# A change to a kernel

A Trainium2 kernel in raw Bass. Each change is traced through the code before it is run; then its result is given, and at the end why.

## The inputs

From the reference program:

~~~python
D_MODEL = 1024
BATCH = 1
SEQ = 512
DEPTH = 2
CHUNK = 64
Q_BLOCK = 128
EPS = 1e-6
ML_HEADS = 4
ML_HD = 256
ML_W = ML_HEADS * ML_HD
ML_CONV = 4
GLA_HEADS = 4
GLA_DK = 64
GLA_DV = 128
GLA_WK = GLA_HEADS * GLA_DK
GLA_W = GLA_HEADS * GLA_DV
GLA_RANK = 16
GLA_TAU = 16.0
DSA_HEADS = 4
DSA_HD = 128
DSA_W = DSA_HEADS * DSA_HD
IDX_HEADS = 8
IDX_DIM = 64
TOPK_MAX = 256
REL_BUCKETS = 32
REL_MAX_DIST = 128
D_MIX = ML_W + GLA_W + DSA_W
COLUMN_LAYOUT = (
    ('ml_q', ML_W), ('ml_k', ML_W), ('ml_v', ML_W), ('ml_o', ML_W), ('ml_z', ML_W),
    ('ml_i', ML_HEADS), ('ml_f', ML_HEADS),
    ('gla_q', GLA_WK), ('gla_k', GLA_WK), ('gla_v', GLA_W), ('gla_a', GLA_RANK), ('gla_r', GLA_W),
    ('dsa_q', DSA_W), ('dsa_k', DSA_W), ('dsa_v', DSA_W), ('dsa_z', DSA_W),
    ('idx_q', IDX_HEADS * IDX_DIM), ('idx_k', IDX_DIM), ('idx_w', IDX_HEADS),
)
N_IN = sum(width for _, width in COLUMN_LAYOUT)
DEPTH_2 = 1
RWKV_HEAD_DIM = 64
DECAY_LORA = 64
N_DIR = 2
def setup_inputs(seed=0):
    out = dict(first_inputs(seed))
    for name, value in second_inputs(seed + 1).items():
        if name != "x":
            out[name + "_2"] = value
    return out
def setup_inputs(seed=0):
    import zlib
    import numpy as np
    out = dict(_drawn_inputs(seed))
    spreads = {}
    factors = {'ml_conv_b': 6.492,
     'ml_b_i': 64.0,
     'ml_norm_g': 3.843,
     'gla_b_a': 8.0,
     'gla_norm_g': 6.122,
     'dsa_q_g': 8.0,
     'dsa_k_g': 8.0,
     'rel_bias': 5.349,
     'rwkv_w2_2': 22.35,
     'rwkv_a2_2': 8.0,
     'rwkv_k_k_2': 16.924,
     'rwkv_k_a_2': 3.056,
     'rwkv_ln_w_2': 15.224,
     'rwkv_ln_b_2': 64.0,
     'da_lq2_2': 3.403,
     'da_lk2_2': 6.97,
     'da_subln_w_2': 12.445,
     'norm_ple_2': 200.0,
     'da_lq1_2': 3.726,
     'da_lk1_2': 3.182,
     'norm_ffn_2': 3.507,
     'rwkv_r_k_2': 3.645}
    for name, (base, spread) in spreads.items():
        noise = np.random.default_rng([zlib.crc32(name.encode()), seed]).standard_normal(out[name].shape)
        drawn = base * np.exp(spread * noise) if base else spread * noise
        out[name] = jnp.asarray(drawn.astype(out[name].dtype))
    for name, factor in factors.items():
        out[name] = (out[name] * factor).astype(out[name].dtype)
    return out
~~~

## The kernel

This version passes the check below. Parts that the changes do not touch are left out, as marked.

~~~python
from contextlib import ExitStack, contextmanager
import math
import concourse.bass as bass
from concourse import mybir
F32 = mybir.dt.float32
F32R = mybir.dt.float32r
ALU = mybir.AluOpType
ACT = mybir.ActivationFunctionType
AX_X = mybir.AxisListType.X
P = 128
S = 512
T = S // P
D = 1024
KD = D // P
DEPTH = 2
CHUNK = 64
PER_HEADS = 4
NCH = S // CHUNK
# ... lines 19 to 25 left out
ML_H, ML_T = 4, 8
# ... lines 27 to 57 left out
class Chain:
    def __init__(self, eng, sem):
        self.eng, self.sem, self.n = eng, sem, 0
    def op(self, ins):
        self.n += 1
        ins.then_inc(self.sem, 1)
    def wait(self):
        self.eng.wait_ge(self.sem, self.n)
# ... lines 66 to 92 left out
def turns(n):
    for _ in range(n):
        yield
def later(side, granules):
    def shift(program, n):
        def shifted(eng, sem):
            yield from turns(n)
            yield from program(eng, sem)
        return shifted
    return Side(side.names, shift(side.tensor, 2 * granules), shift(side.scalar, granules), shift(side.vector, granules))
def product_stage(nc, m, weights, units, splits=(), all_first=False, side=None, banks=NB, norm=None, begun=None, ahead=(), late=(), held=(), stores=(), scaled=None):
# ... lines 104 to 112 left out
    bank, before, last_in = [], [], {}
# ... lines 114 to 119 left out
    total = list(weights) + list(ahead)
# ... lines 121 to 131 left out
    gain, squares, xn, loads = norm or (None, None, None, ())
# ... lines 133 to 191 left out
                                pe.wait_ge(sem["dve_evac"], of("dve", before[j] + 1))
# ... lines 193 to 333 left out
def copy_to(dst, scale=None):
# ... lines 335 to 346 left out
def features(src, dst, n, evac, **kw):
    return [unit(*[feature_job(src, P * j, **kw, **evac(dst(i + j))) for j in range(min(2, n - i))]) for i in range(0, n, 2)]
def tokens(src, dst, groups):
    return [unit(*[token_job(src, t, **copy_to(dst[:, t, g * 256:(g + 1) * 256])) for t in range(T)]) for g in range(groups)]
def head_norms(nc, m, items, width, post, rs, eps=None):
    with stage(nc, "sq_ready", "sum_ready", "log_ready", "rstd_ready", "tile_done", "dve_own") as (block, sem):
# ... lines 353 to 367 left out
        def _(pe):
            for i in range(len(items)):
                for n in range(g):
                    pe.wait_ge(sem["sq_ready"], i * g + n + 1)
                    last = pe.matmul(m.ps[:, i % 8, :], m.ones, m.tmp[:, (i % 2) * 2 + n, :], start=(n == 0), stop=(n == g - 1))
# ... lines 373 to 380 left out
def norm_side(m, name, items, width, post, squares, rs, bank, starts, ready):
    sq, total, log, rstd, own_n = (f"{name}_{n}" for n in ("sq", "sum", "log", "rstd", "own"))
# ... lines 383 to 420 left out
        own = Chain(dve, sem[own_n])
# ... lines 422 to 451 left out
def residual_side(m, name, bank, ends, counts, gain, xn, loads=0, keep=None):
    sq, taken, total, log, rstd, done, high, low = (f"{name}_{n}" for n in ("sq", "taken", "sum", "log", "rstd", "xn", "high", "low"))
# ... lines 454 to 467 left out
            act.wait_ge(sem["dve_evac"], counts[u] - 1 + k)
# ... lines 469 to 479 left out
    def last(act, sem):
# ... lines 481 to 523 left out
def scaled_side(m, name, bank, ends, counts, gain, xn):
    sq, taken, pair, total, log, rstd, done, high, low = (f"{name}_{n}" for n in ("sq", "taken", "pair", "sum", "log", "rstd", "xn", "high", "low"))
# ... lines 526 to 540 left out
                act.wait_ge(sem["dve_evac"], counts[u] - 1 + k)
# ... lines 542 to 557 left out
            dve.wait_ge(sem["dve_evac"], counts[u])
# ... lines 559 to 595 left out
                act.wait_ge(sem["dve_evac"], counts[u] - 1 + k)
# ... lines 597 to 609 left out
        own = Chain(dve, sem["embed_own"])
# ... lines 611 to 655 left out
def mlstm_gates(m, bank, jobs_before_qk, dve_base=0):
# ... lines 657 to 659 left out
        own = Chain(dve, sem["gates_dve"])
# ... lines 661 to 669 left out
        own.op(dve.scalar_tensor_tensor(out=lf, in0=zf, scalar=0.0, in1=lf, op0=ALU.min, op1=ALU.subtract))
# ... lines 671 to 674 left out
        own.op(dve.scalar_tensor_tensor(out=u, in0=m.gate_i, scalar=m.c1("b_i", 1)[0:ML_H, :], in1=F,
                                        op0=ALU.add, op1=ALU.subtract))
# ... lines 677 to 684 left out
        own = Chain(act, sem["gates_act"])
        yield from turns(4)
        act.wait_ge(sem["z_ready"], 1)
        own.op(act.activation(lf, ab, ACT.Exp, scale=-1.0))
        own.wait()
        act.activation(lf, lf, ACT.Ln, bias=1.0).then_inc(sem["log_ready"], 1)
        yield from turns(5)
        act.wait_ge(sem["u_ready"], 1)
        own.op(act.activation(em, em, ACT.Exp, scale=-1.0))
# ... lines 694 to 696 left out
            act.wait_ge(sem["dve_evac"], dve_base + i + 1)
# ... lines 698 to 701 left out
    def tensor(pe, sem):
# ... lines 703 to 705 left out
        for j in range(T):
            last = pe.matmul(m.ps[:, bank, j * ML_H:(j + 1) * ML_H], u[:, j * P:(j + 1) * P], m.ident[0:ML_H, 0:ML_H],
# ... lines 708 to 718 left out
        own = Chain(dve, sem["last_head"])
# ... lines 720 to 723 left out
def mlstm_stage(nc, m, ahead):
# ... lines 725 to 727 left out
    with stage(nc, "rows_ready", "qk_ready", "arg_ready", "exp_ready", "w_ready", "num_done", "pv_done", "num_copied", "den_read",
# ... lines 729 to 742 left out
        def _(pe):
            def scores(n):
# ... lines 745 to 747 left out
                for kk in range(2):
                    last = pe.matmul(m.ps[:, 1 + n % 2, 0:S - j * P], k[:, 2 * h + kk, j * P:(j + 1) * P],
# ... lines 750 to 786 left out
                act.activation(a, a, ACT.Exp, scale=-1.0).then_inc(sem["exp_ready"], 1)
# ... lines 788 to 818 left out
                dve.wait_ge(sem["exp_ready"], n + 1)
# ... lines 820 to 854 left out
            act.wait_ge(sem["dve_evac"], 2 * h + 2)
# ... lines 856 to 863 left out
        act.activation(rstd, rstd, ACT.Exp, scale=-0.5).then_inc(sem["ml_rstd"], 1)
# ... lines 865 to 951 left out
        own = Chain(dve, sem["gla_dve"])
# ... lines 953 to 1004 left out
        own = Chain(act, sem["gla_act"])
# ... lines 1006 to 1047 left out
        own.op(dve.scalar_tensor_tensor(out=x, in0=x, scalar=(qg if i < DSA_H else kg), in1=rstd, op0=ALU.mult, op1=ALU.mult))
# ... lines 1049 to 1055 left out
def index_side(m, banks, turn_bank, start, base=0):
# ... lines 1057 to 1086 left out
        own = Chain(dve, sem["idx_own"])
# ... lines 1088 to 1115 left out
        own = Chain(dve, sem["topk_own"])
# ... lines 1117 to 1135 left out
def dsa_side(m, banks):
    q, k, v, off = m.dsa_q, m.dsa_k, m.dsa_v, m.dsa_off
    sbank, tbank, obank = (m.ps[:, b, :] for b in banks)
    scale = 128 ** -0.5
# ... lines 1140 to 1171 left out
    def vector(dve, sem):
        own = Chain(dve, sem["dsa_own"])
        for g in range(N + 4):
            n = g - 2
            if 0 <= n < N:
                h, t = steps[n]
                w = (t + 1) * P
                dve.wait_ge(sem["exp_ready"], n + 1)
# ... lines 1180 to 1185 left out
            if g < N:
# ... lines 1187 to 1190 left out
                if g >= 2:
                    dve.wait_ge(sem["exp_ready"], g - 1)
# ... lines 1193 to 1206 left out
    def scalar(act, sem):
        for g in range(N + 3):
            n = g - 1
            if 0 <= n < N:
# ... lines 1211 to 1215 left out
                act.activation(m.tmp[:, 2 + n % 2, 0:w], m.tmp[:, n % 2, 0:w], ACT.Exp, bias=m.cols[:, 2 + n % 2:3 + n % 2],
                               accum_out=m.cols[:, 4 + n % 2:5 + n % 2]).then_inc(sem["exp_ready"], 1)
# ... lines 1218 to 1226 left out
    return Side(["qk_ready", "logits_ready", "neg_ready", "exp_ready", "prob_ready", "tr_ready", "tr_copied", "o_ready",
                 "o_taken", "dsa_own"], tensor, scalar, vector)
def shifted(m, i):
# ... lines 1230 to 1236 stand in the diff
            own.wait()
        o = m.rw_u[:, i, :]
        own.op(dve.tensor_scalar(o, ps, keep[:, i:i + 1], None, ALU.mult))
        own.wait()
        own.op(dve.scalar_tensor_tensor(out=o[:, 1:S], in0=ps[:, 0:S - 1], scalar=mp[:, i:i + 1], in1=o[:, 1:S],
                                        op0=ALU.mult, op1=ALU.add))
        own.wait()
        return dve.scalar_tensor_tensor(out=o[:, 0:S - 1], in0=ps[:, 1:S], scalar=mn[:, i:i + 1],
                                        in1=o[:, 0:S - 1], op0=ALU.mult, op1=ALU.add)
    return dict(dve=go)
def rwkv_keys_side(m, banks, base=0):
# ... lines 1248 to 1269 stand in the diff
        yield from turns(2)
        for i in range(4):
            act.wait_ge(sem["clamped"], i + 1)
            act.activation(m.tmp[:, i, :], m.tmp[:, i, :], ACT.Ln, scale=two20).then_inc(sem["keys_log"], 1)
# ... lines 1274 to 1295 stand in the diff
            for i in range(4):
# ... lines 1297 to 1303 stand in the diff
def every(mask):
# ... lines 1305 to 1311 stand in the diff
        mats = m.rw_mats[:, 8 * d:8 * d + 8, :]
        self.AT, self.BT, self.M, self.MT, self.MbT, self.MkT, self.L, self.T1 = (mats[:, n, :] for n in range(8))
        self.nPZ = mats[:, 0:2, :].rearrange("p a (t n) -> p (a t) n", n=P)
        self.keys = m.rw_keys[d]
        self.kap, self.bet, self.kha = (self.keys[:, n, :] for n in range(3))
        self.rho = [self.keys[:, 3 + n, :] for n in range(2)]
        self.kap_rho = [self.keys[:, 0:4 + n:3 + n, :] for n in range(2)]
# ... lines 1319 to 1324 stand in the diff
        self.g, self.h = m.rw_gh[d]
# ... lines 1326 to 1338 left out
def rwkv_stage(nc, m):
    ways = [Way(m, 0), Way(m, 1)]
    ch = chunked
    PER = 4
    names = ("at_ready", "bt_ready", "a_ready", "at_copied", "mb_masked", "bt_masked", "mk_masked", "bv_ready", "bv_copied",
             "lev_ready", "m_ready", "mt_ready", "t1_ready", "t1_copied", "x_ready", "xt_ready", "pz_ready", "pz_copied",
             "ry_ready", "ry_taken", "gh_ready", "gh_taken", "k_ready", "ex_ready", "exp_ready", "tok_ready")
# ... lines 1346 to 1352 stand in the diff
                return m.ps[:, w.bank + n, :]
            def within(w, banks, lhsT, rhs, cols):
                for t in range(T):
                    for p, hh in QUADS:
                        c = 2 * t + p
                        cs, at = slice(c * 64, c * 64 + 64), t * P
                        if cols == 2:
                            out = m.ps[HALF[p], w.bank + banks[hh], at:at + P].rearrange("p (a n) -> p a n", a=2)
                            ins = pe.matmul(out, lhsT[HALF[hh], cs], rhs[HALF[hh], :, cs], start=True, stop=True)
                        else:
                            ins = pe.matmul(m.ps[HALF[p], w.bank + banks[hh], at:at + 64], lhsT[HALF[hh], cs], rhs[HALF[hh], cs],
                                            start=True, stop=True)
                return ins
            def product(w, out, lhsT, rhs):
                for x in range(NCH):
                    cols = slice(64 * x, 64 * x + 64)
                    for p in range(2):
                        ins = pe.matmul(out[HALF[p], cols], lhsT[HALF[p], cols], rhs[HALF[p], cols], start=True, stop=True)
                return ins
            def lora(i, n):
# ... lines 1373 to 1379 stand in the diff
                w, x = ways[n % 2], n // 2
# ... lines 1381 to 1389 stand in the diff
                pe.wait_ge(sem["gh_taken1"], 2 * i + 2)
# ... lines 1391 to 1412 left out
            def beside(i, slot):
# ... lines 1414 to 1419 left out
                if i and slot < 6:
                    if slot == 0:
                        pe.wait_ge(sem["bv_copied1"], i + 1)
# ... lines 1423 to 1445 stand in the diff
                    for x in range(NCH):
                        cols, v = slice(64 * x, 64 * x + 64), i * P + 64 * (x // T)
# ... lines 1448 to 1508 left out
        def _(act):
            def sigmoids(i, n):
                w, x, y = ways[n % 2], ("w0", "a0")[n // 2], n // 2
                act.wait_ge(sem["side_ready"], side_before(i - 1) + n + 1)
# ... lines 1513 to 1519 stand in the diff
            def turned(i, n):
                w, x = ways[n % 2], n // 2
                act.wait_ge(sem["side_ready"], side_before(i) + (0 if i == PER - 1 else 4) + n + 1)
# ... lines 1523 to 1529 left out
            def beside(i, slot):
                if i + 1 < PER:
                    if slot < 4:
                        sigmoids(i + 1, slot)
                    if slot in (6, 7):
# ... lines 1535 to 1544 stand in the diff
                    at = m.ps[:, w.bank:w.bank + 2, :].rearrange("p a (t x n) -> p (a t) x n", x=2, n=64)
                    act.activation(ch(w.AT), at[:, :, 0, :], ACT.Copy).then_inc(sem[f"at_copied{w.d}"], 1)
                for w in ways:
# ... lines 1548 to 1573 left out
        def _(dve):
# ... lines 1575 to 1581 stand in the diff
                own.wait()
                if w.d == 0:
                    dve.tensor_tensor(w.sg, w.cum, w.sg, ALU.subtract).then_inc(sem["ex_ready0"], 1)
                else:
                    total = ch(w.cum)[:, :, CHUNK - 1:CHUNK].broadcast_to([P, NCH, CHUNK])
                    own.op(dve.tensor_tensor(ch(w.ex), total, ch(w.cum), ALU.subtract))
                    own.wait()
# ... lines 1589 to 1602 stand in the diff
                dve.tensor_tensor(w.rho[i % 2], m.rw_u[:, i, :], w.ex_in, ALU.mult).then_inc(sem[f"k_ready{w.d}"], 1)
                dve.tensor_tensor(w.kha, kd, w.ex_neg, ALU.mult).then_inc(sem[f"k_ready{w.d}"], 1)
# ... lines 1605 to 1611 stand in the diff
                for w in ways:
# ... lines 1613 to 1621 left out
            def beside(i, slot):
# ... lines 1623 to 1626 left out
                if i + 1 < PER:
                    if slot in (2, 3):
# ... lines 1629 to 1640 stand in the diff
                    dve.wait_ge(sem[f"at_copied{w.d}"], i + 1)
                    dve.tensor_tensor(ch(w.MbT), first[:, :, 1, :], every(w.incl), ALU.mult).then_inc(sem[f"mb_masked{w.d}"], 1)
                for w in ways:
                    second = m.ps[:, w.bank + 2:w.bank + 4, :].rearrange("p a (t x n) -> p (a t) x n", x=2, n=64)
                    dve.wait_ge(sem[f"bt_ready{w.d}"], i + 1)
                    dve.tensor_tensor(ch(w.BT), second[:, :, 0, :], every(w.strict), ALU.mult).then_inc(sem[f"bt_masked{w.d}"], 1)
                    dve.tensor_tensor(ch(w.MkT), second[:, :, 1, :], every(w.incl), ALU.mult).then_inc(sem[f"mk_masked{w.d}"], 1)
                for w in ways:
                    own.op(dve.tensor_tensor(ch(w.MT), ch(w.AT), every(w.lev[:, 0:64]), ALU.mult))
                    a = m.ps[:, w.bank:w.bank + 2, :].rearrange("p a (t x n) -> p (a t) x n", x=2, n=64)
                    dve.wait_ge(sem[f"a_ready{w.d}"], i + 1)
                    own.op(dve.tensor_tensor(ch(w.M), a[:, :, 0, :], every(w.levT[:, 0:64]), ALU.mult))
                for w in ways:
                    own.wait()
                    dve.tensor_tensor(ch(w.M), eye, ch(w.M), ALU.subtract).then_inc(sem[f"m_ready{w.d}"], 1)
                    dve.tensor_tensor(ch(w.MT), eye, ch(w.MT), ALU.subtract).then_inc(sem[f"mt_ready{w.d}"], 1)
                for n in range(1, LAST + 1):
                    beside(i, 2 * n - 2)
                    for w in ways:
                        if n < LAST:
                            dve.wait_ge(sem[f"x_ready{w.d}"], (LAST - 1) * i + n)
                            dve.wait_ge(sem[f"m_ready{w.d}"], LAST * i + n)
                            dve.tensor_tensor(w.M, w.M, m.ps[:, w.bank + 1, :], ALU.subtract).then_inc(sem[f"m_ready{w.d}"], 1)
                        dve.wait_ge(sem[f"xt_ready{w.d}"], LAST * i + n)
                        dve.wait_ge(sem[f"mt_ready{w.d}"], (LAST + 1) * i + n)
                        dve.tensor_tensor(w.MT, w.MT, m.ps[:, w.bank + 3, :], ALU.subtract).then_inc(sem[f"mt_ready{w.d}"], 1)
                    beside(i, 2 * n - 1)
                if i + 1 < PER:
                    dve.wait_ge(sem["tok_ready0"], 3 * i + 3)
                    dve.wait_ge(sem["tok_ready1"], 3 * i + 3)
                    for w in ways:
# ... lines 1672 to 1679 stand in the diff
                        dve.tensor_copy(y, both[:, 1, :, :, :]).then_inc(sem["ry_taken0"], 1)
# ... lines 1681 to 1683 left out
                for w in ways:
                    both = m.ps[:, w.bank:w.bank + 2, :].rearrange("q p (y t n) -> q y p t n", y=2, n=64)
                    g, h = (x.rearrange("q (p t n) -> q p t n", p=2, n=64) for x in (w.g, w.h))
                    eye4 = m.eye64.rearrange("q (p t n) -> q p t n", p=1, t=1).broadcast_to([P, 2, T, 64])
                    el = m.rw_el[:, i % 2, w.d, :].rearrange("q (t p n) -> q p t n", p=2, n=1).broadcast_to([P, 2, T, 64])
                    dve.wait_ge(sem[f"gh_ready{w.d}"], i + 1)
                    dve.tensor_tensor(g, both[:, 0, :, :, :], eye4, ALU.add).then_inc(sem[f"gh_taken{w.d}"], 1)
                    dve.tensor_tensor(h, both[:, 1, :, :, :], el, ALU.mult).then_inc(sem[f"gh_taken{w.d}"], 1)
def rwkv_finish_side(m, bank):
    ways = [Way(m, 0), Way(m, 1)]
    y, last = m.rw_y, PER_HEADS - 1
    work = m.rw_square
    small = m.ps[:, bank + 2, :]
    def tensor(pe, sem):
# ... lines 1698 to 1713 left out
        pe.wait_ge(sem["s_ready"], 2 * (NCH - 2))
# ... lines 1715 to 1731 left out
        for i in range(4):
            pe.wait_ge(sem["rk_ready"], i + 1)
# ... lines 1734 to 1745 stand in the diff
        yield
        for i in range(4):
            act.wait_ge(sem["var_ready"], i + 1)
            act.activation(m.tmp[:, i, :], m.ps[:, bank + i, :], ACT.Ln, scale=1.0 / 64, bias=m.gn_eps).then_inc(sem["var_log"], 1)
        act.wait_ge(sem["var_log"], 4)
        for i in range(4):
            act.activation(m.tmp[:, i, :], m.tmp[:, i, :], ACT.Exp, scale=-0.5).then_inc(sem["y_rstd"], 1)
        yield
    def vector(dve, sem):
        own = Chain(dve, sem["finish_own"])
# ... lines 1756 to 1769 left out
        dve.tensor_tensor(y[:, last, :], y[:, last, :], small, ALU.add).then_inc(sem["yi_taken"], 1)
# ... lines 1771 to 1774 left out
        for i in range(4):
            dve.wait_ge(sem["var_ready"], i + 1)
            dve.scalar_tensor_tensor(out=work[:, i, :], in0=m.rw_u[:, i, :], scalar=m.c2("r_k", 4)[:, i:i + 1],
                                     in1=m.rw_kds[:, i, :], op0=ALU.mult, op1=ALU.mult).then_inc(sem["rk_ready"], 1)
        for i in range(4):
            dve.wait_ge(sem["bonus_ready"], i + 1)
            dve.tensor_tensor(m.rw_kds[:, i, :], m.ps[:, bank + i, :], m.rw_u[:, 8 + i, :], ALU.mult).then_inc(sem["bonus_taken"], 1)
# ... lines 1782 to 1785 left out
        dve.wait_ge(sem["bonus_taken"], 4)
# ... lines 1787 to 1791 left out
        for i in range(4):
            dve.wait_ge(sem["gate_ready"], i + 1)
# ... lines 1794 to 1800 stand in the diff
    q, k, v = m.da_q, m.da_k, m.da_v
    scale = 64 ** -0.5
# ... lines 1803 to 1809 left out
    def tensor(pe, sem):
# ... lines 1811 to 1813 left out
        pe.wait_ge(sem["rw_done"], 4)
# ... lines 1815 to 1826 left out
        for g in range(END):
# ... lines 1828 to 1848 left out
            if g < N:
                h, t = steps[g]
                for c in range(2):
                    if g:
                        pe.wait_ge(sem["exp_ready"], 2 * g - 1 + c)
# ... lines 1854 to 1870 left out
                                   scale=scale, accum_out=m.cols[:, 20 + u % 4:21 + u % 4]).then_inc(sem["exp_ready"], 1)
# ... lines 1872 to 1892 left out
        own = Chain(dve, sem["diff_own"])
        dve.tensor_tensor(m.cols[0:64, 8:10], m.c2("lq", 2)[0:64, :], m.c2("lk", 2)[0:64, :], ALU.mult).then_inc(sem["lam_in"], 1)
        own.op(dve.tensor_scalar(gain, m.c2("subln", 1), 1.0 - LAMBDA0, None, ALU.mult))
        dve.wait_ge(sem["rw_done"], 4)
# ... lines 1897 to 1920 left out
                dve.wait_ge(sem["exp_ready"], 2 * n + 2)
# ... lines 1922 to 1977 left out
def build(nc, w_first, w_second, small1, small2, consts, rel, xT, pT, vec_scratch, out, tap=None):
    m = Memory()
    STAGES[0] = 0
    with ExitStack() as ctx:
# ... lines 1982 to 1998 left out
        arena = sb("arena", [P, ARENA, S])
        m.arena = arena
# ... lines 2001 to 2008 left out
        m.cols = sb("cols", [P, 32])
        base = sb("base", [P, 5 * P + 2 * S])
# ... lines 2011 to 2013 left out
        m.ps = ctx.enter_context(nc.psum_tensor("ps", [P, 8, S], F32))
        m.c1 = lambda n, w: small[:, C1[n]:C1[n] + w]
        m.c2 = lambda n, w: small[:, C2[n]:C2[n] + w]
        m.ident, m.ones, m.halves, m.causal = (base[:, n * P:(n + 1) * P] for n in range(4))
        m.chunk_incl_f = base[:, 4 * P:5 * P]
        m.reset, m.pick = (base[:, 5 * P + n * S:5 * P + (n + 1) * S] for n in range(2))
# ... lines 2020 to 2027 left out
        m.rows = arena[:, 38:44, :]
# ... lines 2029 to 2050 left out
        m.rw_u = arena[:, 15:30, :]
        m.rw_vtok, m.rw_kk, m.rw_kds = arena[:, 0:4, :], arena[:, 4:8, :], arena[:, 8:12, :]
# ... lines 2053 to 2055 left out
        m.rw_el = m.rw_masks[:, 1088:1120].rearrange("p (b d c) -> p b d c", b=2, d=2)
        m.rw_y = arena[:, 42:46, :]
        m.rw_work = work[:, 0:8, :]
        m.rw_mats = work[:, 0:16, :]
# ... lines 2060 to 2065 stand in the diff
        m.rw_gh = [[arena[:, 34 + d, :], arena[:, 36 + d, :]] for d in range(2)]
# ... lines 2067 to 2082 left out
        with stage(nc, "loaded", "vec_ready", "vec_copied", "vec_out", "toep_in", "flipped", "own", "zeroed") as (block, sem):
# ... lines 2084 to 2086 left out
                    sp.dma_start(m.xT[:, k, :], xT[k, :, :]).then_inc(sem["own"], 16)
# ... lines 2088 to 2095 left out
                sp.wait_ge(sem["own"], 16 * KD)
            @block.scalar
            def _(act):
                act.dma_start(base[:, 0:5 * P], consts[:, 0:5 * P]).then_inc(sem["loaded"], 16)
                act.dma_start(base[:, 5 * P:5 * P + 2 * S], consts[:, CC["reset"]:CC["reset"] + 2 * S]).then_inc(sem["loaded"], 16)
# ... lines 2101 to 2150 left out
        def second_and_next(layer, after, weights_after, gain, xn, loads, side_after, keep=None):
            cols = features(m.x, lambda i: arena[:, i, :], 8, copy_to)
            cols += tokens(m.x, m.dsa_v, 2)
            cols += features(m.x, lambda i: m.yT[:, 12 + i, :], 4, silu_to)
            cols += features(m.x, lambda i: m.yT[:, i, :], 8, lambda y: times(ACT.Sigmoid, y))
            cols += features(m.x, lambda i: arena[:, 20 + i, :], 4, copy_to)
            cols += tokens(m.x, m.gla_v, 2)
            qkv_jobs = count(cols, "act")
            cols += features(m.x, lambda i: m.yT[:, 8 + i, :], 4, silu_to)
            act_jobs = count(cols, "act")
            silu_gate = features(m.x, lambda i: m.yT[:, i, :], 8, lambda y: times(ACT.Silu, y))
            for u in silu_gate:
                u["banks"] = 2
            cols += silu_gate
            at, jobs, gated = granules(cols), sum(len(u["jobs"]) for u in cols), count(cols, "dve")
            outs = [unit(*[feature_job(m.y, P * j, **add_to(m.xT[:, f + j, :])) for j in range(2)], granules=4) for f in range(0, KD, 2)]
            for n, u in enumerate(outs):
                u["in"] = ((0, 1), (2, 3))[n % 2]
            outs[0]["by_tile"] = True
            outs[0]["needs"] = lambda tile: ("y_low", 1 + max(split_at.index(k) for k in range(tile + 1)))
            outs[1]["after"] = [("gla_out", GLA_H)]
            dsa = [(at - 8 + 2 * k if k < 3 else at + 1, [("o_taken", DSA_H)] + ([("read_done", NCH - 1)] if k == 3 else []), 12 + k) for k in range(4)]
            mixed = [(at - 6 + 2 * (k // 2), [("dve_evac", gated - 8 + k + 1)], k) for k in range(3)]
            mixed += [(at, [("dve_evac", gated - 8 + k + 1), ("mm_ready", jobs)], k) for k in range(3, 8)]
            mixed += [(at + 2, [("gla_out", k + 1)], 8 + k) for k in range(4)]
            items = sorted(dsa + mixed, key=lambda item: item[0])
            place_of = [*range(8), *range(12, 16), *range(8, 12)]
            split_at = [place_of[item[2]] for item in items]
            items = [(turn, ready, m.yT[:, k, :], *y_tiles[place_of[k]]) for turn, ready, k in items]
            end = at + granules(outs)
            ends = [at + 4 * n + 3 for n in range(4)]
            counts = [gated + 2 * n + 2 for n in range(4)]
            both = cols + outs
            after[0]["needs"] = lambda tile: ("next_low", tile + 1)
            after[0]["by_tile"] = True
            late = [(end - 8, ("gla_out", GLA_H), *loads[0])] + [(end + 4, ("mm_ready", jobs + KD), *load) for load in loads[1:]]
            residual, last = residual_side(m, "next", 7, ends, counts, gain, xn, loads=1, keep=keep)
            product_stage(nc, m, second_weights(layer) + weights_after, both + after, banks=4, begun=0, late=late, held=[last],
                          side=together(mlstm_last(m), topk_side(m), dsa_norms(m, 7, start=2, q_jobs=0),
                                        later(dsa_side(m, (4, 5, 6)), DSA_AT),
                                        mlstm_norm(m, 7, start=DSA_AT + 6),
                                        split_side("y", items),
                                        later(gla_side(m, (6, 7, 2, 3, 4, 5), qkv_jobs, act_jobs), GLA_AT),
                                        residual,
                                        later(side_after(count(both, "act"), count(both, "dve")), end)))
# ... lines 2196 to 2199 left out
        for layer in range(DEPTH - 1):
            mlstm_stage(nc, m, second_weights(layer)[:NRAW])
            units, weights = first_products(layer + 1)
            second_and_next(layer, units, weights, m.c1("norm_g", 8), m.normed, [small_in[layer + 1]], first_sides)
        def w2(first, n):
            return [w_second[i, :, g * GRAN:(g + 1) * GRAN] for i in range(first, first + n) for g in range(2)]
# ... lines 2206 to 2212 stand in the diff
                   (m.rope_sin, consts[:, CC["rope_sin"]:CC["rope_sin"] + S]),
# ... lines 2214 to 2217 left out
        def gated_add(f):
            total, g = m.da_gates[:, f, :], m.da_gates[:, 8 + f, :]
# ... lines 2220 to 2228 left out
        cols = features(m.x, lambda i: arena[:, i, :], 8, copy_to) + tokens(m.x, m.da_v, 2)
# ... lines 2230 to 2289 left out
def lay_out(inputs):
# ... lines 2291 to 2298 left out
    def rows(w, kt, lo, width):
# ... lines 2300 to 2309 left out
    first, small1 = [], []
# ... lines 2311 to 2391 left out
    put("reset", np.tile((np.arange(S) % CHUNK != 0)[None, :], (P, 1)))
# ... lines 2393 to 2426 left out
~~~

## The check

Each version is built for the chip and then run in the instruction-level simulator with its race detector on. The run must end, and the outputs must be finite and agree with the reference within bounds. A version can fail by a data race, a semaphore race, a deadlock, NaN or inf, wrong values, a read of memory that it has not written, or a refusal by the build. The simulator fills memory that was never written with NaN and refuses most reads of bytes that still belong to an earlier tile.

## Change 1, to the kernel above

~~~diff
--- before.py
+++ after.py
@@ -1230,7 +1230,7 @@
     mp, mn = m.c2("mu_prev", 15), m.c2("mu_next", 15)
     keep = m.cols[:, 8:23]
     def go(dve, ps, own):
-        if i == 0:
+        if i == 12:
             own.op(dve.tensor_tensor(keep, mp, mn, ALU.add))
             own.wait()
             own.op(dve.tensor_scalar(keep, keep, -1.0, 1.0, ALU.mult, ALU.add))
@@ -1248,22 +1248,71 @@
     kk, k, v = m.rw_kk, m.rw_u[:, 4:8, :], m.rw_u[:, 8:12, :]
     two20 = 2.0 ** 20
     square = m.rw_kds
+    temps, first = m.rw_first_temps, m.rw_first
+    kds = (m.rw_kds[:, 0, :], m.rw_kd1)
     def vector(dve, sem):
-        yield from turns(8)
-        dve.wait_ge(sem["dve_evac"], base + 8)
+        own = Chain(dve, sem["keys_own"])
+        yield from turns(3)
+        for d, (sg, a, cum, ex, ex_in, ex_neg) in enumerate(temps):
+            dve.wait_ge(sem["sig_ready"], d + 1)
+            own.op(dve.tensor_tensor_scan(cum, m.reset, sg, 0.0, ALU.mult, ALU.add))
+            own.wait()
+            if d == 0:
+                dve.tensor_tensor(ex, cum, sg, ALU.subtract).then_inc(sem["ex_ready"], 1)
+            else:
+                total = chunked(cum)[:, :, CHUNK - 1:CHUNK].broadcast_to([P, NCH, CHUNK])
+                own.op(dve.tensor_tensor(chunked(ex), total, chunked(cum), ALU.subtract))
+                own.wait()
+                dve.tensor_tensor(cum, ex, sg, ALU.add).then_inc(sem["ex_ready"], 1)
+        yield from turns(2)
+        dve.wait_ge(sem["dve_evac"], base + 6)
         for i in range(4):
             dve.tensor_scalar(kk[:, i, :], k[:, i, :], m.c2("k_k", 4)[:, i:i + 1], None, ALU.mult).then_inc(sem["kk0_ready"], 1)
-        yield from turns(2)
+        yield from turns(3)
         for i in range(4):
             dve.wait_ge(sem["keys_sum"], i + 1)
             dve.tensor_scalar(m.tmp[:, i, :], m.ps[:, banks[i], :], 1e-24, None, ALU.max).then_inc(sem["clamped"], 1)
-        yield from turns(2)
+        yield
         for i in range(4):
             dve.wait_ge(sem["inv_ready"], i + 1)
             dve.tensor_tensor(kk[:, i, :], kk[:, i, :], m.tmp[:, i, :], ALU.mult).then_inc(sem["keys_done"], 1)
         yield
+        own.op(dve.tensor_scalar(m.cols[:, 24:25], m.c2("k_a", 4)[:, 0:1], -1.0, 1.0, ALU.mult, ALU.add))
+        dve.wait_ge(sem["keys_done"], 4)
+        own.wait()
+        for d, (sg, a, cum, ex, ex_in, ex_neg) in enumerate(temps):
+            dve.wait_ge(sem["sig_ready"], d + 3)
+            own.op(dve.tensor_scalar(kds[d], a, m.c2("k_a", 4)[:, 0:1], m.cols[:, 24:25], ALU.mult, ALU.add))
+            own.op(dve.tensor_tensor(a, a, kk[:, 0, :], ALU.mult))
+            own.wait()
+            own.op(dve.tensor_tensor(kds[d], kds[d], m.rw_u[:, 4, :], ALU.mult))
+        yield
+        dve.wait_ge(sem["dve_evac"], base + 8)
+        own.wait()
+        for d, (sg, a, cum, ex, ex_in, ex_neg) in enumerate(temps):
+            kap, bet, kha, rho = first[d]
+            dve.wait_ge(sem["exp_ready"], 3 * d + 3)
+            own.op(dve.tensor_tensor(kap, kk[:, 0, :], ex, ALU.mult))
+            own.op(dve.tensor_tensor(bet, a, ex_neg, ALU.mult))
+            own.op(dve.tensor_tensor(rho, m.rw_u[:, 0, :], ex_in, ALU.mult))
+            own.op(dve.tensor_tensor(kha, kds[d], ex_neg, ALU.mult))
+            last = CHUNK - 1 if d == 0 else 0
+            own.op(dve.tensor_copy(m.rw_el[:, 0, d, :], chunked(ex_in)[:, :, last]))
+            yield
+        own.wait()
+        own.op(dve.tensor_tensor(kds[0], kds[0], kds[1], ALU.add))
+        own.wait()
+        yield
     def scalar(act, sem):
-        yield from turns(9)
+        yield from turns(2)
+        act.wait_ge(sem["dve_evac"], base + 1)
+        act.activation(m.rw_u[:, 12, :], m.rw_u[:, 12, :], ACT.Tanh).then_inc(sem["lora_in"], 1)
+        yield
+        for n in range(4):
+            act.wait_ge(sem["lora_ready"], n + 1)
+            act.activation(temps[n % 2][n // 2], m.ps[:, banks[n], :], ACT.Sigmoid,
+                           bias=m.c2(("w0", "a0")[n // 2], 8)[:, 4 * (n % 2):4 * (n % 2) + 1]).then_inc(sem["sig_ready"], 1)
+        yield from turns(4)
         for i in range(4):
             act.wait_ge(sem["kk0_ready"], i + 1)
             act.activation(square[:, i, :], kk[:, i, :], ACT.Square).then_inc(sem["keys_sq"], 1)
@@ -1274,22 +1323,30 @@
         act.wait_ge(sem["keys_log"], 4)
         for i in range(4):
             act.activation(m.tmp[:, i, :], m.tmp[:, i, :], ACT.Exp, scale=-0.5, bias=m.ten_ln2).then_inc(sem["inv_ready"], 1)
-        yield from turns(2)
+        yield
+        for d, (sg, a, cum, ex, ex_in, ex_neg) in enumerate(temps):
+            act.wait_ge(sem["ex_ready"], d + 1)
+            act.activation(ex_in, cum, ACT.Exp, scale=-RATE).then_inc(sem["exp_ready"], 1)
+            act.activation(ex_neg, cum, ACT.Exp, scale=RATE).then_inc(sem["exp_ready"], 1)
+            act.activation(ex, ex, ACT.Exp, scale=-RATE).then_inc(sem["exp_ready"], 1)
+        yield from turns(3)
         for t in range(T):
             act.wait_ge(sem["values_turned"], t + 1)
             act.activation(m.rw_vtok[:, t, :], m.ps[:, banks[t], :], ACT.Copy).then_inc(sem["values_done"], 1)
-        yield from turns(2)
-        act.wait_ge(sem["dve_evac"], base + 13)
-        act.activation(m.rw_u[:, 12, :], m.rw_u[:, 12, :], ACT.Tanh).then_inc(sem["values_done"], 1)
-        yield
-        act.wait_ge(sem["dve_evac"], base + 15)
-        act.activation(m.rw_u[:, 14, :], m.rw_u[:, 14, :], ACT.Sigmoid).then_inc(sem["values_done"], 1)
+        yield
     def tensor(pe, sem):
-        yield from turns(21)
+        yield from turns(5)
+        pe.wait_ge(sem["lora_in"], 1)
+        pe.wait_ge(sem["dve_evac"], base + 2)
+        for n in range(4):
+            w2, x, rows = (("w2", m.rw_u[:, 12, :]), ("a2", m.rw_u[:, 13, :]))[n // 2] + (HALF[n % 2],)
+            pe.matmul(m.ps[:, banks[n], :], m.c2(w2, 512)[rows, 0:P], x[rows, :], start=True, stop=True).then_inc(sem["lora_ready"], 1)
+        yield from turns(11)
+        pe.wait_ge(sem["sig_ready"], 4)
         for i in range(4):
             pe.wait_ge(sem["keys_sq"], i + 1)
             pe.matmul(m.ps[:, banks[i], :], m.halves, square[:, i, :], start=True, stop=True).then_inc(sem["keys_sum"], 1)
-        yield from turns(4)
+        yield from turns(9)
         pe.wait_ge(sem["dve_evac"], base + 12)
         for t in range(T):
             pe.wait_ge(sem["clamped"], t + 1)
@@ -1297,7 +1354,8 @@
                 ins = pe.transpose(m.ps[:, banks[t], i * P:(i + 1) * P], v[:, i, t * P:(t + 1) * P], m.ident)
             ins.then_inc(sem["values_turned"], 1)
     return Side(["kk0_ready", "keys_sq", "keys_sum", "keys_log", "inv_ready", "clamped", "keys_done", "values_turned",
-                 "values_done"], tensor, scalar, vector)
+                 "values_done", "lora_in", "lora_ready", "sig_ready", "ex_ready", "exp_ready", "keys_own"], tensor, scalar, vector)
+HALF = (slice(0, 64), slice(64, 128))
 RATE = math.exp(-0.5)
 def chunked(x):
     return x.rearrange("p (c n) -> p c n", n=CHUNK)
@@ -1305,7 +1363,6 @@
     return mask.rearrange("p (a n) -> p a n", a=1).broadcast_to([P, NCH, CHUNK])
 QUADS = ((0, 0), (1, 1), (0, 1), (1, 0))
 LAST = 5
-HALF = (slice(0, 64), slice(64, 128))
 class Way:
     def __init__(self, m, d):
         self.d, self.bank = d, 4 * d
@@ -1319,6 +1376,10 @@
         tok = m.rw_tok[d]
         self.cat = tok[:, 0:2, :].rearrange("p a (t n) -> p (a t) n", n=P)
         self.bet_t, self.kha_t = by_tile(tok[:, 2, :]), by_tile(tok[:, 3, :])
+        first = m.rw_first[d]
+        self.kap_of, self.bet_of, self.kha_of = ((lambda i, n=n: first[n] if i == 0 else self.keys[:, n, :]) for n in range(3))
+        self.rho_of = lambda i: first[3] if i == 0 else self.rho[i % 2]
+        self.kap_rho_of = lambda i: m.rw_first_pair[d] if i == 0 else self.kap_rho[i % 2]
         self.sg, self.a, self.cum = m.rw_temps[d]
         self.ex_in, self.ex_neg = m.tmp[:, 2 * d, :], m.tmp[:, 2 * d + 1, :]
         self.ex = self.sg if d == 0 else m.rs[:, 2, :]
@@ -1346,7 +1407,7 @@
     with stage(nc, "dve_own", "side_ready", "sig_ready", "gs_ready", "s_ready", "yi_ready", "yi_taken",
                *[f"{n}{d}" for d in range(2) for n in names]) as (block, sem):
         def side_before(i):
-            return 0 if i < 0 else 4 + 10 * i
+            return 10 * i
         @block.tensor
         def _(pe):
             def bank(w, n):
@@ -1373,7 +1434,7 @@
                 w2, x, d = (("w2", m.rw_u[:, 12, :]), ("a2", m.rw_u[:, 13, :]))[n // 2] + (n % 2,)
                 rows = HALF[d]
                 if n:
-                    pe.wait_ge(sem["sig_ready"], 4 * i + n)
+                    pe.wait_ge(sem["sig_ready"], 4 * (i - 1) + n)
                 pe.matmul(m.ps[:, 2, :], m.c2(w2, 512)[rows, i * P:(i + 1) * P], x[rows, :], start=True,
                           stop=True).then_inc(sem["side_ready"], 1)
             def turn(i, n):
@@ -1381,9 +1442,9 @@
                 if n:
                     pe.wait_ge(sem[f"tok_ready{(n - 1) % 2}"], 3 * i + (n - 1) // 2 + 1)
                 elif i + 1 < PER:
-                    pe.wait_ge(sem["sig_ready"], 4 * (i + 2))
+                    pe.wait_ge(sem["sig_ready"], 4 * (i + 1))
                 for t in range(T):
-                    ins = pe.transpose(m.ps[:, 2, t * P:(t + 1) * P], (w.kap, w.bet, w.kha)[x][:, t * P:(t + 1) * P], m.ident)
+                    ins = pe.transpose(m.ps[:, 2, t * P:(t + 1) * P], (w.kap_of, w.bet_of, w.kha_of)[x](i)[:, t * P:(t + 1) * P], m.ident)
                 ins.then_inc(sem["side_ready"], 1)
             def walk(i, n):
                 pe.wait_ge(sem["gh_taken0"], 2 * i + 2)
@@ -1423,23 +1484,21 @@
                     walk(i - 1, slot + 1)
                 if i and slot == 7:
                     walk_out(i - 1)
-            for n in range(4):
-                lora(0, n)
             for i in range(PER):
                 for w in ways:
-                    pe.wait_ge(sem[f"k_ready{w.d}"], 4 * i + 3)
                     if i:
+                        pe.wait_ge(sem[f"k_ready{w.d}"], 4 * i - 1)
                         pe.wait_ge(sem[f"gh_taken{w.d}"], 2 * i)
-                    within(w, (0, 1), w.bet, w.kap_rho[i % 2], 2).then_inc(sem[f"at_ready{w.d}"], 1)
+                    within(w, (0, 1), w.bet_of(i), w.kap_rho_of(i), 2).then_inc(sem[f"at_ready{w.d}"], 1)
                 for w in ways:
-                    pe.wait_ge(sem[f"k_ready{w.d}"], 4 * i + 4)
                     if i:
+                        pe.wait_ge(sem[f"k_ready{w.d}"], 4 * i)
                         pe.wait_ge(sem[f"ry_taken{w.d}"], 2 * i)
-                    within(w, (2, 3), w.kha, w.kap_rho[i % 2], 2).then_inc(sem[f"bt_ready{w.d}"], 1)
+                    within(w, (2, 3), w.kha_of(i), w.kap_rho_of(i), 2).then_inc(sem[f"bt_ready{w.d}"], 1)
                 for w in ways:
                     pe.wait_ge(sem[f"at_copied{w.d}"], i + 1)
                     pe.wait_ge(sem[f"mb_masked{w.d}"], i + 1)
-                    within(w, (0, 1), w.kap, w.bet, 1).then_inc(sem[f"a_ready{w.d}"], 1)
+                    within(w, (0, 1), w.kap_of(i), w.bet_of(i), 1).then_inc(sem[f"a_ready{w.d}"], 1)
                 for w in ways:
                     pe.wait_ge(sem[f"bt_masked{w.d}"], i + 1)
                     pe.wait_ge(sem[f"mk_masked{w.d}"], i + 1)
@@ -1513,7 +1572,7 @@
                 act.activation((w.sg, w.a)[y], m.ps[:, 2, :], ACT.Sigmoid,
                                bias=m.c2(x, 8)[:, 4 * w.d + i:4 * w.d + i + 1]).then_inc(sem["sig_ready"], 1)
             def exponentials(i, w):
-                act.wait_ge(sem[f"ex_ready{w.d}"], i + 1)
+                act.wait_ge(sem[f"ex_ready{w.d}"], i)
                 act.activation(w.ex_in, w.cum, ACT.Exp, scale=-RATE).then_inc(sem[f"exp_ready{w.d}"], 1)
                 act.activation(w.ex_neg, w.cum, ACT.Exp, scale=RATE).then_inc(sem[f"exp_ready{w.d}"], 1)
                 act.activation(w.sg, w.ex, ACT.Exp, scale=-RATE).then_inc(sem[f"exp_ready{w.d}"], 1)
@@ -1535,10 +1594,6 @@
                         exponentials(i + 1, ways[slot - 6])
                 if slot >= 4:
                     turned(i, slot - 4)
-            for n in range(4):
-                sigmoids(0, n)
-            for w in ways:
-                exponentials(0, w)
             for i in range(PER):
                 for w in ways:
                     act.wait_ge(sem[f"at_ready{w.d}"], i + 1)
@@ -1575,7 +1630,7 @@
             own = Chain(dve, sem["dve_own"])
             eye = every(m.eye64)
             def sums(i, w):
-                dve.wait_ge(sem["sig_ready"], 4 * i + w.d + 1)
+                dve.wait_ge(sem["sig_ready"], 4 * (i - 1) + w.d + 1)
                 own.op(dve.tensor_tensor_scan(w.cum, m.reset, w.sg, 0.0, ALU.mult, ALU.add))
                 if w.d == 0:
                     own.op(dve.tensor_scalar(m.cols[:, 24:25], m.c2("k_a", 4)[:, i:i + 1], -1.0, 1.0, ALU.mult, ALU.add))
@@ -1589,14 +1644,14 @@
                     dve.tensor_tensor(w.cum, w.ex, w.sg, ALU.add).then_inc(sem["ex_ready1"], 1)
             def rates(i, w):
                 kd = m.rw_kds[:, i, :] if w.d == 0 else m.rw_kd1
-                dve.wait_ge(sem["sig_ready"], 4 * i + w.d + 3)
+                dve.wait_ge(sem["sig_ready"], 4 * (i - 1) + w.d + 3)
                 own.op(dve.tensor_scalar(kd, w.a, m.c2("k_a", 4)[:, i:i + 1], m.cols[:, 24:25], ALU.mult, ALU.add))
                 own.op(dve.tensor_tensor(w.a, w.a, m.rw_kk[:, i, :], ALU.mult))
                 own.wait()
                 own.op(dve.tensor_tensor(kd, kd, m.rw_u[:, 4 + i, :], ALU.mult))
             def keys(i, w):
                 kd = m.rw_kds[:, i, :] if w.d == 0 else m.rw_kd1
-                dve.wait_ge(sem[f"exp_ready{w.d}"], 3 * i + 3)
+                dve.wait_ge(sem[f"exp_ready{w.d}"], 3 * i)
                 own.wait()
                 dve.tensor_tensor(w.kap, m.rw_kk[:, i, :], w.sg, ALU.mult).then_inc(sem[f"k_ready{w.d}"], 1)
                 dve.tensor_tensor(w.bet, w.a, w.ex_neg, ALU.mult).then_inc(sem[f"k_ready{w.d}"], 1)
@@ -1605,7 +1660,7 @@
                 last = CHUNK - 1 if w.d == 0 else 0
                 own.op(dve.tensor_copy(m.rw_el[:, i % 2, w.d, :], ch(w.ex_in)[:, :, last]))
                 if w.d:
-                    dve.wait_ge(sem["k_ready0"], 4 * i + 4)
+                    dve.wait_ge(sem["k_ready0"], 4 * i)
                     own.op(dve.tensor_tensor(m.rw_kds[:, i, :], m.rw_kds[:, i, :], kd, ALU.add))
             def walk(i, n):
                 dve.wait_ge(sem["gs_ready"], 6 * i + n)
@@ -1629,12 +1684,6 @@
                         sums(i + 1, ways[slot - 2])
                     if slot in (4, 5):
                         rates(i + 1, ways[slot - 4])
-            for w in ways:
-                sums(0, w)
-            for w in ways:
-                rates(0, w)
-            for w in ways:
-                keys(0, w)
             for i in range(PER):
                 for w in ways:
                     first = m.ps[:, w.bank:w.bank + 2, :].rearrange("p a (t x n) -> p (a t) x n", x=2, n=64)
@@ -1672,8 +1721,9 @@
                         keys(i + 1, w)
                 for w in ways:
                     both = m.ps[:, w.bank + 2:w.bank + 4, :].rearrange("q p (y t n) -> q y p t n", y=2, n=64)
-                    rho, y = (x.rearrange("q (t p n) -> q p t n", p=2, n=64) for x in (w.rho[i % 2], m.rw_y[:, i, :]))
-                    to = rho if i + 1 < PER else m.rw_last_rho[:, w.d, :].rearrange("q (t p n) -> q p t n", p=2, n=64)
+                    rho, y = (x.rearrange("q (t p n) -> q p t n", p=2, n=64) for x in (w.rho_of(i), m.rw_y[:, i, :]))
+                    to = w.rho[i % 2] if i + 1 < PER else m.rw_last_rho[:, w.d, :]
+                    to = to.rearrange("q (t p n) -> q p t n", p=2, n=64)
                     dve.wait_ge(sem[f"ry_ready{w.d}"], i + 1)
                     dve.tensor_tensor(to, rho, both[:, 0, :, :, :], ALU.add).then_inc(sem[f"ry_taken{w.d}"], 1)
                     if w.d == 0:
@@ -1734,12 +1784,15 @@
             pe.wait_ge(sem["var_log"], i + 1)
             pe.matmul(m.ps[:, bank + i, :], m.halves, work[:, i, :], start=True, stop=True).then_inc(sem["bonus_ready"], 1)
         yield from turns(2)
+        pe.wait_ge(sem["gate_in"], 1)
         for i in range(4):
             pe.wait_ge(sem["bonus_taken"], i + 1)
             pe.matmul(m.ps[:, bank + i, :], m.c2("g2", 512)[:, i * P:(i + 1) * P], m.rw_u[:, 14, :], start=True,
                       stop=True).then_inc(sem["gate_ready"], 1)
     def scalar(act, sem):
-        yield from turns(3)
+        yield
+        act.activation(m.rw_u[:, 14, :], m.rw_u[:, 14, :], ACT.Sigmoid).then_inc(sem["gate_in"], 1)
+        yield from turns(2)
         for i in range(4):
             act.wait_ge(sem["d_ready"], i + 1)
             act.activation(work[:, i, :], y[:, i, :], ACT.Square).then_inc(sem["y_sq"], 1)
@@ -1794,7 +1847,7 @@
             dve.tensor_tensor(y[:, i, :], y[:, i, :], m.ps[:, bank + i, :], ALU.mult).then_inc(sem["rw_done"], 1)
         yield
     return Side(["gs_ready", "s_ready", "yi_ready", "yi_taken", "mean_ready", "d_ready", "y_sq", "var_ready", "var_log", "y_rstd",
-                 "rk_ready", "bonus_ready", "bonus_taken", "gate_ready", "rw_done", "finish_own"], tensor, scalar, lambda dve, sem: iter(())), vector
+                 "rk_ready", "bonus_ready", "bonus_taken", "gate_in", "gate_ready", "rw_done", "finish_own"], tensor, scalar, lambda dve, sem: iter(())), vector
 LAMBDA0 = 0.8 - 0.6 * math.exp(0.0)
 ROPE_AT, DIFF_AT = 8, 11
 def diff_side(m, banks, qk_jobs):
@@ -2060,6 +2113,9 @@
         m.rw_keys = [work[:, 16:21, :], work[:, 21:26, :]]
         m.rw_temps = [[work[:, 26, :], work[:, 27, :], work[:, 28, :]], [work[:, 29, :], arena[:, 30, :], arena[:, 31, :]]]
         m.rw_kd1 = arena[:, 32, :]
+        m.rw_first = [[arena[:, n, :] for n in (34, 35, 36, 43)], [arena[:, n, :] for n in (11, 44, 45, 37)]]
+        m.rw_first_pair = [arena[:, 34:44:9, :], arena[:, 11:38:26, :]]
+        m.rw_first_temps = [[arena[:, n, :] for n in (38, 39, 40, 38, 30, 31)], [arena[:, n, :] for n in (41, 46, 47, 48, 49, 42)]]
         m.rw_last_rho = arena[:, 30:32, :]
         m.rstd_mix = arena[:, 33, :]
         m.rw_square = arena[:, 19:23, :]
@@ -2206,7 +2262,8 @@
         rwkv_in = [(small[:, 0:N2], small2), (m.rw_masks[:, 0:1088], consts[:, CC["clevel_f"]:CC["clevel_f"] + 1088])]
         xn = arena[:, 16:24, :]
         mlstm_stage(nc, m, second_weights(DEPTH - 1)[:NRAW])
-        second_and_next(DEPTH - 1, features(m.x, lambda i: i, 15, lambda i: shifted(m, i)), w2(0, 8)[0:16], m.c2("norm_mix", 8), xn,
+        projections, slots = features(m.x, lambda i: i, 15, lambda i: shifted(m, i)), (6, 2, 3, 0, 4, 5, 1, 7)
+        second_and_next(DEPTH - 1, [projections[n] for n in slots], [w for n in slots for w in w2(n, 1)], m.c2("norm_mix", 8), xn,
                         rwkv_in, lambda act_base, dve_base: rwkv_keys_side(m, (4, 5, 6, 7), base=dve_base), keep=m.rstd_mix)
         rwkv_stage(nc, m)
         rope_in = [(m.rope_cos, consts[:, CC["rope_cos"]:CC["rope_cos"] + S]),
~~~

### Trace

1. The diff, hunk by hunk.
   - `shifted`: the `keep` columns (cols 8:23) are built at i == 12 instead of 0.
   - `rwkv_keys_side`: head 0's lora, sigmoid, scan, exponentials and keys are added. Semaphores `lora_in`, `lora_ready`, `sig_ready`, `ex_ready`, `exp_ready`, `keys_own`; banks 4..7; turn counts change; the gate sigmoid leaves.
   - `HALF` moves up. `Way` gets `*_of(i)` selectors.
   - `rwkv_stage`: the prologue for i = 0 goes; counts of `side_ready`, `sig_ready`, `ex_ready`, `exp_ready`, `k_ready` shift down.
   - `to` becomes `w.rho[i % 2]` with input `rho_of(i)`.
   - Finish side: gate sigmoid and `gate_in`.
   - `build`: `rw_first` (arena 34,35,36,43 / 11,44,45,37), pairs, temps (38..42, 46..49, 30, 31).
   - Projections are reordered by slots (6,2,3,0,4,5,1,7), weights likewise.

2. Order and counts of projections. Units hold two features: 12,13 | 4,5 | 6,7 | 0,1 | 8,9 | 10,11 | 2,3 | 14. So `dve_evac` base+1 is feature 12, base+2 is 13, base+6 ends 4..7, base+8 ends 0,1, base+12 ends 8..11. Each wait names the right tile: Tanh on 12 at base+1, lora at base+2, `kk` at base+6, rho from `rw_u[:, 0]` at base+8, transposes of v at base+12. `keep` is built in the first unit issued. `w2(n,1)` gives two granules per unit, 16 in all as before.

3. Does early writing of `rw_u` overrun `xn` (arena 16:24)? Unit 2 writes arena 19,20. The first unit has `needs` on `next_low` for each tile, so its product follows the splitting of all eight `xn` tiles.

4. Banks 4..7 at the new PE turn 5. Could gla, dsa or the residual still read them? The lora waits `dve_evac` base+2, which needs x, hence the residual's bank-7 reading, hence the out products, hence `gla_out` and `o_taken`. Later reuse waits `sig_ready` 4, then `clamped` t+1. Each bank has its reader waited for.

5. c2 weights read by PE and ACT for the first time here: they come from the same load as `mu_prev`, which the DVE evacuations use before incrementing `dve_evac`; both engines wait on that semaphore or on its descendants. The load's own wait line is left out.

6. Turns by hand (tensor two per granule, the others one).
   - ACT: 2 Tanh, 3 sigmoids, 7 squares, 9 logs and inverses, 10 exponentials, 13 value copies.
   - DVE: 3 scans, 5 `kk`, 8 clamps, 9 keys, 10 rates, 11 and 12 products, then the kds sum at 13.
   - PE: 5 lora, 16 sums (granule 8), 25 transposes (granule 12.5).
   
   DVE turn 3 needs ACT 3, which needs PE 5, which needs ACT 2 and the first unit's evacuation. The second unit uses the other banks of four, so PE 5 does not need DVE past turn 3. DVE 8 needs PE 16, which needs ACT 7, which needs DVE 5. ACT 9 needs DVE 8, DVE 9 needs ACT 9. ACT 13 needs PE 25. No cycle among these.

7. One narrow spot: DVE turn 5 waits its own `dve_evac` base+6, and the third unit occupies granules 4 and 5. Were its evacuations issued after turn 5, the engine would wait on itself. The loop that places turns against evacuations is left out. The printed `ends = at + 4 * n + 3` with `counts = gated + 2 * n + 2` treats a unit as evacuated at its last granule's turn, and `scaled_side`, written to the same pair of arguments, holds `dve.wait_ge(sem["dve_evac"], counts[u])`. That favours turn 5 being late enough, without proving it.

8. Keys side data. n = 0..3 write arena 38, 41, 39, 46; DVE waits d+1 for sg and d+3 for a. Scan, `own.wait()`, then subtraction; for d = 0 `ex` is sg's tile in place, so ACT reads ready data after `ex_ready` 1. For d = 1 `ex` (48) is waited before cum is rewritten. `exp_ready` 3 and 6 precede the products. The Trainium skill's VectorE page says back-to-back DVE operations do not make read-after-write safe; each such read-after-write pair here has a wait between. Column 24 lies outside cols 8:23.

9. Square tiles: `rw_kds` is arena 8:12, so kap of d = 1 (arena 11) and `kds[0]` (arena 8) reuse them. DVE has waited `keys_sum` 4 by then, so PE has read them. `rates(3, ·)` rewrites arena 11 only in iteration 2.

10. Live bytes under the temps: m.x is still read by later units. `m.rows` is arena 38:44 in the mLSTM stage, which m.x outlives, so m.x cannot hold those tiles. Tiles 46..49 and the arena's size are in lines left out.

11. Recurrence counts. `side_before(i) = 10 * i`: four loras and six turns per i < 3; `turned(3, n)` waits 30+n+1. `keys(1)` raises `k_ready` to 4: waits 3 and 4 for i = 1. `exp_ready` 3i, `ex_ready` i, `sig_ready` 4(i-1)+… all match the first producer at i = 1. At i = 3 the `k_ready` waits are 11 and 12, with 12 made.

12. Reads of first keys against reuse. Pairs: `34:44:9` gives 34 and 43, `11:38:26` gives 11 and 37. In iteration 0 `g`/`h` overwrite 34, 36, 35, 37. Before that DVE has waited `a_ready`, `bt_ready` and both `tok_ready` 3, covering the products and transposes; rho of d = 1 (37) is read by DVE's own earlier `ry` addition. `rw_y[:, 1..3]` (43..45) is written from i = 1. `w.rho[0]` gets a full write through `to` before walks read it.

13. Gate: the Sigmoid on `rw_u[:, 14]` now runs two stages after its producer; PE waits `gate_in` 1. Removed waits base+13 and base+15 have no other user printed.

14. Weighing: nothing printed fails. The riskiest access is the first keys under `rw_gh`, closed by `tok_ready` 3 and `a_ready`; the largest doubt is DVE's self-wait at turn 5, a hang if wrong. The forecast is that the version passes.

Verdict before the run: it passes the check (chance of passing: 72 in 100).

### Result

The version was refused by the build.

~~~text
AssertionError: semaphore name "exp_ready_6" already allocated
  line 2266, in build: second_and_next(DEPTH - 1, [projections[n] for n in slots], [w for n in slots for w in w2(n, 1)], m.c2("norm_mix", 8), xn,
  line 2244, in second_and_next: product_stage(nc, m, second_weights(layer) + weights_after, both + after, banks=4, begun=0, late=late, held=[last],
  line 133, in product_stage: with stage(nc, *side.names, "loaded", "sq_ready", "pair_ready", "sum_ready", "norm_log", "rstd_ready", "xn_ready", "mm_ready", "granule_used", "act_evac", "dve_evac", "dve_own", "high_ready", "low_ready", "x_high", "late", "stored",
  line 69, in stage: sems = {n: nc.alloc_semaphore(name=f"{n}_{STAGES[0]}") for n in names}
~~~

## Trying a fix

The build refuses a second semaphore named `exp_ready_6`. `stage` allocates one semaphore per entry of `names` as `f"{n}_{STAGES[0]}"`, and `second_and_next` puts all sides into one `product_stage` through `together`. There `dsa_side` already lists `exp_ready`; change 1 adds the same string to the list returned by `rwkv_keys_side`. Both become `exp_ready_6` in that stage. Sharing one semaphore would not help, because `dsa_side` counts its own exponentials from one, as the keys side does. The repair needs a name of its own for the keys side: in its list, its three increments and its one wait. `keys_exp` follows that side's prefix and leaves `dsa_side`, also used in the earlier layer, alone. No other added name is duplicated in a printed list of this stage.

~~~diff
--- before.py
+++ after.py
@@ -1292,5 +1292,5 @@
         for d, (sg, a, cum, ex, ex_in, ex_neg) in enumerate(temps):
             kap, bet, kha, rho = first[d]
-            dve.wait_ge(sem["exp_ready"], 3 * d + 3)
+            dve.wait_ge(sem["keys_exp"], 3 * d + 3)
             own.op(dve.tensor_tensor(kap, kk[:, 0, :], ex, ALU.mult))
             own.op(dve.tensor_tensor(bet, a, ex_neg, ALU.mult))
@@ -1327,7 +1327,7 @@
         for d, (sg, a, cum, ex, ex_in, ex_neg) in enumerate(temps):
             act.wait_ge(sem["ex_ready"], d + 1)
-            act.activation(ex_in, cum, ACT.Exp, scale=-RATE).then_inc(sem["exp_ready"], 1)
-            act.activation(ex_neg, cum, ACT.Exp, scale=RATE).then_inc(sem["exp_ready"], 1)
-            act.activation(ex, ex, ACT.Exp, scale=-RATE).then_inc(sem["exp_ready"], 1)
+            act.activation(ex_in, cum, ACT.Exp, scale=-RATE).then_inc(sem["keys_exp"], 1)
+            act.activation(ex_neg, cum, ACT.Exp, scale=RATE).then_inc(sem["keys_exp"], 1)
+            act.activation(ex, ex, ACT.Exp, scale=-RATE).then_inc(sem["keys_exp"], 1)
         yield from turns(3)
         for t in range(T):
@@ -1355,5 +1355,5 @@
             ins.then_inc(sem["values_turned"], 1)
     return Side(["kk0_ready", "keys_sq", "keys_sum", "keys_log", "inv_ready", "clamped", "keys_done", "values_turned",
-                 "values_done", "lora_in", "lora_ready", "sig_ready", "ex_ready", "exp_ready", "keys_own"], tensor, scalar, vector)
+                 "values_done", "lora_in", "lora_ready", "sig_ready", "ex_ready", "keys_exp", "keys_own"], tensor, scalar, vector)
 HALF = (slice(0, 64), slice(64, 128))
 RATE = math.exp(-0.5)
~~~

The keys side then allocates `keys_exp_6` beside `exp_ready_6`, and its counts 3 and 6 remain those of its own six exponentials. No count or order changes. What the refusal hid stays open: the DVE's wait for `base + 6` at turn 5 against its own evacuation, the tiles 46 to 49 in left-out lines, and names in left-out lists, `gate_in` included. These doubts leave a pass more likely than not. Chance of passing: 70 in 100.

The patched version failed with a data race.

~~~text
RaceCondition: Single-core race (core 0)
WRITE(arena) without proper synchronization with prior op READ(arena) which is DVE instruction #1150, but this WRITE is only synchronized with DVE instructions through #1149.
Prior Instruction I-16803 : DVE TensorTensor wait:S[ry_ready1_7]>=1 out=[dt.float32@work_set+12288:[[15360, 128], [64, 2], [128, 4], [1, 64]]] in=[dt.float32@arena_set+18944:[[25600, 128], [64, 2], [128, 4], [1, 64]], dt.float32@ps_set+3072:[[4096, 128], [512, 2], [1, 256]]] op=AluOpType.add  update:S[ry_taken1_7]++1
Current Instruction I-16811 : DVE TensorTensor out=[dt.float32@arena_set+18944:[[25600, 128], [1, 512]]] in=[dt.float32@ps_set+2304:[[4096, 128], [512, 2], [1, 256]], dt.float32@arena_set+7240:[[25600, 128], [1, 2], [2, 4], [0, 64]]] op=AluOpType.mult  update:S[gh_taken1_7]++1
~~~

### A second try, on top of the first

The first try's fault is gone: the build passed, the run reached `rwkv_stage`, and a race that the refusal hid now shows. Offset 18944 is 37 * 512, so arena tile 37. Change 1 puts way 1's first rho there through `m.rw_first`, while `m.rw_gh` makes the same tile way 1's `h`. I-16803 reads it as `rho_of(0)` in the `ry` addition and raises `ry_taken1`; I-16811 writes `h`. Both are DVE instructions, and waiting for `gh_ready1` orders PE work, not that read: DVE is known only through #1149, the read is #1150. Step 12 leaned on program order here. DVE must wait for `ry_taken` at 2, the two increments of iteration 0 that PE's `2 * i` wait implies. Way 0's rho, tile 43, is rewritten only after iteration 1's `bt_ready`, behind that PE wait.

~~~diff
--- before.py
+++ after.py
@@ -1737,4 +1737,6 @@
                     eye4 = m.eye64.rearrange("q (p t n) -> q p t n", p=1, t=1).broadcast_to([P, 2, T, 64])
                     el = m.rw_el[:, i % 2, w.d, :].rearrange("q (t p n) -> q p t n", p=2, n=1).broadcast_to([P, 2, T, 64])
+                    if i == 0:
+                        dve.wait_ge(sem[f"ry_taken{w.d}"], 2)
                     dve.wait_ge(sem[f"gh_ready{w.d}"], i + 1)
                     dve.tensor_tensor(g, both[:, 0, :, :, :], eye4, ALU.add).then_inc(sem[f"gh_taken{w.d}"], 1)
~~~

The wait follows the additions it counts in DVE's own program, so it cannot block if both ways raise `ry_taken` twice in iteration 0; way 1's second increment is in left-out lines, but PE's wait for 2 at i = 1 already requires it. Later increments come after the wait. Tiles 34 to 36 are read by PE only and were passed before the message. What remains is a further hidden race in later iterations or the finish side, or wrong values. Chance of passing: 83 in 100.

The patched version passed the check.

The run confirms both patches together; the first was run alone and met the race, the second was not run without the first, and the patched version was not run on a chip. The reported race is gone and the change kept. Whether a chip could let this write reach the tile before the earlier DVE read has ended is not shown; the run shows only that the wait satisfies the check. "DVE must wait for `ry_taken` at 2" is too strong: the read raises the first count, and 1 was not tried. Way 1's second count rests on left-out lines. Way 0, whose `h` lies in tile 36, waits needlessly in iteration 0.

## Why change 1 failed

One stage may allocate each semaphore name once: `stage` gives all its names one suffix, as the first message shows, and the allocator asserts before any instruction of the stage is made. Before the change the keys side listed no "exp_ready", and the uses in `rwkv_stage` and `diff_side` belong to other stages.

The second fault's rule is that a DVE write over bytes that an earlier DVE instruction reads needs a wait that covers the read, where the check does not accept issue order alone. The rule comes from the race message. The check did let pass the in-place rewrite of `w.a` in `rates`, right behind a read of it. Before the change, direction 1's rho lay in `w.rho`, within `m.rw_keys`, and `h` lay in another tile, so the write of `h` met no such read. `ry_taken` is raised by the read itself, so waiting for it orders the two.

On a chip. The build refuses this version, so no program exists and nothing reaches a chip.

The trace in hindsight. Step 1 listed "`sig_ready`, `ex_ready`, `exp_ready`, `keys_own`" and no later step compared them with the other sides of the stage. Step 8 then counted "`exp_ready` 3 and 6" as if the name belonged to this side alone. `norm_side` even prefixes its names with `{name}_`. A search for each added name would have shown the clash, so step 14's "nothing printed fails" was false.

Step 12 was wrong on one point. It closed direction 1's rho by "DVE's own earlier `ry` addition", and the run of the first patch failed there: issue order did not satisfy the check. Step 14 called these accesses closed by `tok_ready` 3 and `a_ready`, which track neither that addition nor its end.

Step 7's doubt about turn 5 did not come true: the patched version keeps that turn and its wait, and the run ended. The recounts of steps 2 and 11 hold.

To carry over. When a change adds semaphore names to a side that is merged with others into one stage, compare each name with the lists of every side in that `together(...)` and with the stage's own names. When it reuses tiles, look for a DVE read and a later DVE write of the same bytes that only queue order separates; where the check does not accept that order, as here, give the write a wait that covers the read.
